# A change to a kernel

A Trainium2 kernel in raw Bass. Each change is traced through the code before it is run; then its result is given, and at the end why.

## The inputs

From the reference program:

~~~python
D_MODEL = 1024
BATCH = 1
SEQ = 512
DEPTH = 2
CHUNK = 64
HGRN_BLOCK = 16
SB_BLOCK = 128
N_EVEN = (DEPTH + 1) // 2
N_ODD = DEPTH // 2
A_HEADS = 4
A_DK = 128
A_DV = 128
A_QK = A_HEADS * A_DK
A_V = A_HEADS * A_DV
B_HEADS = 4
B_HD = 128
B_WIDTH = B_HEADS * B_HD
P_EVEN = 2 * A_QK + 2 * A_V + 3 * B_WIDTH
MIX_EVEN = A_V + B_WIDTH
C_HEADS = 8
C_DQK = 64
C_DV = 128
C_QK = C_HEADS * C_DQK
C_V = C_HEADS * C_DV
C_CONV = 4
P_ODD = 2 * C_QK + 2 * C_V + 2 * C_HEADS
FFN_DIM = 2816
FFN_CONV = 3
EPS = 1e-6
DEPTH_2 = 1
HEAD_DIM = 64
N_HEADS = D_MODEL // HEAD_DIM
N_HEADS_A = N_HEADS // 2
N_HEADS_B = N_HEADS - N_HEADS_A
DILATED_CONFIGS = ((128, 1), (512, 4), (2048, 16))
BLOCK = 128
KV_RANK = D_MODEL // 8
IDX_HEADS = 8
IDX_DIM = 64
IDX_SCALE = (IDX_HEADS * IDX_DIM) ** -0.5
TOPK_MAX = 256
D_FF = -(-8 * D_MODEL // (3 * 256)) * 256
D_IN = sum(SPLITS)
_drawn_inputs = setup_inputs
def setup_inputs(seed=0):
    out = dict(first_inputs(seed))
    for name, value in second_inputs(seed + 1).items():
        if name != "x":
            out[name + "_2"] = value
    return out
def setup_inputs(seed=0):
    import zlib
    import numpy as np
    out = dict(_drawn_inputs(seed))
    spreads = {}
    factors = {'norm_mix_g': 4.187,
     'norm_ffn_g': 4.337,
     'hgrn_norm_g': 7.382,
     'odd_conv_b': 7.48,
     'odd_norm_g': 8.0,
     'ffn_conv_b': 5.152,
     'b_ada_2': 3.361,
     'g_attn_2': 3.771,
     'kv_norm_g_2': 8.0,
     'g_ffn_2': 8.0,
     'g_final_2': 2.791}
    for name, (base, spread) in spreads.items():
        noise = np.random.default_rng([zlib.crc32(name.encode()), seed]).standard_normal(out[name].shape)
        drawn = base * np.exp(spread * noise) if base else spread * noise
        out[name] = jnp.asarray(drawn.astype(out[name].dtype))
    for name, factor in factors.items():
        out[name] = (out[name] * factor).astype(out[name].dtype)
    return out
~~~

## The kernel

This version passes the check below. Parts that the changes do not touch are left out, as marked.

~~~python
from contextlib import ExitStack
import numpy as np
import concourse.bass as bass
from concourse import mybir
F32 = mybir.dt.float32
F32R = mybir.dt.float32r
U8 = mybir.dt.uint8
ALU = mybir.AluOpType
ACT = mybir.ActivationFunctionType
ds = bass.ds
P = 128
D = 1024
T = 512
KT = D // P
NTB = T // P
FF = 2816
FT = FF // P
EPS = 1e-6
CHUNK = 1024
RAW = 2
SPL = 4
# ... lines 22 to 26 left out
COLS = [("ada_b", 144), ("norm_mix_g", 16), ("norm_ffn_g", 16), ("hgrn_g", 4),
        ("oconv_w", 32), ("oconv_b", 8), ("onorm_g", 8), ("fconv_w", 132), ("fconv_b", 44),
        ("final_g", 8), ("g_attn", 8), ("kv_g", 1), ("g_ffn", 8), ("g_final", 8), ("eps", 1), ("gate_b", 2)]
COL = {}
NCOL = 0
for _name, _n in COLS:
    COL[_name] = NCOL
    NCOL += _n
PHASES = [("even_in", 28, (9, 9, 5, 5)), ("even_out", 8, (2, 2, 2, 2)), ("ffn0", 44, (11, 11, 11, 11)),
          ("down0", 24, (2, 2, 2, 2)), ("odd_in", 24, (4, 4, 4, 4)), ("odd_out", 8, (2, 2, 2, 2)),
          ("ffn1", 44, (11, 11, 11, 11)), ("down1", 24, (2, 2, 2, 2)), ("idx_in", 6, (2, 2, 1, 1)),
          ("attn_in", 16, (5, 5, 3, 3)), ("attn_out", 8, (2, 2, 2, 2)), ("ffn2", 44, (11, 11, 11, 11)),
          ("down2", 24, (2, 2, 2, 2))]
N0, G0 = {}, {}
NCHUNK = 0
_g = (1, 1, 1, 1)
for _name, _n, _u in PHASES:
    N0[_name], G0[_name] = NCHUNK, _g
    NCHUNK += _n
# ... lines 46 to 52 stand in the diff
BANK_I = [(0, 0), (1, 0), (2, 0), (1, 384)]
BANK_J = [(1, 384), (2, 0), (1, 0), (0, 0)]
def slopes():
    s = 2.0 ** (-8.0 * (np.arange(N_HEADS, dtype=np.float32) + 1.0) / N_HEADS)
    return [float(v) for v in s[0::2]], [float(v) for v in s[1::2]]
SLOPE_A, SLOPE_B = slopes()
PAIR_J = [[(1, 384), (2, 0), (1, 0), (0, 0)], [(4, 384), (2, 256), (4, 0), (3, 0)]]
SCORE_ORDER = [(0, 3), (1, 3), (0, 1), (1, 2), (0, 2), (1, 1), (0, 0), (1, 0)]
# ... lines 61 to 66 stand in the diff
WIDE_OUT = 3
SPREAD_BANK = (2, 1, 2, 1, 2, 3, 1, 2)
SPREAD_AFTER = {2: 1, 3: 2, 4: 3, 6: 4, 7: 5}
CONST = [("ident", 128), ("ones", 128), ("neg_incl", 128), ("neg_ones", 128), ("after", 128),
         ("neg", 128), ("zero", 128), ("dist", 512), ("logmult", 512), ("sel", 1024), ("selcol", 64)]
CST = {}
# ... lines 73 to 77 left out
def constants():
# ... lines 79 to 82 left out
    c[:, CST["ones"]:][:, :128] = 1.0
# ... lines 84 to 90 left out
    mult = (dist >= 0) * ((dist <= 128).astype(int) + (dist % 4 == 0) + (dist % 16 == 0))
# ... lines 92 to 105 left out
class Link:
    def __init__(self, eng, sem):
        self.eng, self.sem, self.n = eng, sem, 0
    def __call__(self, ins):
        ins.then_inc(self.sem, 1)
        self.n = self.n + 1
        self.eng.wait_ge(self.sem, self.n)
# ... lines 113 to 117 left out
def build(nc, x_in, wstream, adastream, c_in, cols_in, const_in, mask_in, gatew_in, wuk_in, wuv_in, out):
    with ExitStack() as ctx:
        def sem(name):
            return ctx.enter_context(nc.semaphore(name))
        def sb(name, shape, dt=F32, where=ctx):
            return where.enter_context(nc.sbuf_tensor(name, shape, dt))
        X = sb("x_res", [P, KT, T])
        raw = sb("w_raw", [P, RAW, CHUNK])
        whi = [sb(f"w_hi{s}", [P, CHUNK], F32R) for s in range(SPL)]
        wlo = [sb(f"w_lo{s}", [P, CHUNK], F32R) for s in range(SPL)]
        ada_raw = sb("ada_raw", [P, ADA_SLOTS, CHUNK])
        cols = sb("cols", [P, NCOL])
        cact = sb("c_act", [P, 2, D])
        modv = sb("modv", [P, 144])
        modsum = sb("mod_sums", [P, 4])
        acol = sb("acol", [P, 64 + KT])
        cst = sb("cst", [P, CST["dist"]])
        masks = sb("masks", [P, NMASK, P], U8)
# ... lines 136 to 141 stand in the diff
        G = [ctx.enter_context(nc.psum_tensor(f"gemm{i}", [P, T], F32)) for i in range(4)]
        M = [ctx.enter_context(nc.psum_tensor(f"mix{i}", [P, T], F32)) for i in range(4)]
        normps = M[2]
        rstdps = M[3]
        def const(name, n=128, rows=P):
            return cst[0:rows, CST[name]:CST[name] + n]
        def col(name, i=0, n=1):
            return cols[:, ds(COL[name] + i, n)]
        with ExitStack() as r:
            Hhi = sb("h_hi", [P, KT, T], F32R, r)
            Hlo = sb("h_lo", [P, KT, T], F32R, r)
# ... lines 153 to 229 left out
        const_in_sem = sem("const_loaded")
        x_loaded = [sem(f"x_loaded{m}") for m in range(4)]
        cols_loaded = sem("cols_loaded")
        mask_loaded = sem("mask_loaded")
        c_loaded = [sem(f"c_loaded{m}") for m in range(2)]
        small_loaded = sem("small_loaded")
        raw_loaded = [sem(f"raw_loaded{i}") for i in range(RAW)]
        ada_first = [sem(f"ada_first{i}") for i in range(KT)]
        ada_loaded = [sem(f"ada_loaded{i}") for i in range(ADA_SLOTS)]
        ada_used = sem("ada_used")
        mod_added = sem("mod_added")
        cact_ready = sem("c_silu")
        w_hi_done = sem("w_hi_done")
        w_split = sem("w_split")
        pe_done = sem("pe_done")
# ... lines 245 to 250 stand in the diff
        rms_ready = sem("rms_ready")
        rstd_ready = sem("rstd_ready")
        rstd_bc = sem("rstd_bcast")
        t_ready = sem("t_tiles")
        hhi_ready = sem("h_hi_tiles")
        h_ready = sem("h_tiles")
        y_ready = sem("ffn_y")
        z_ready = sem("ffn_z")
        phi_ready = sem("ffn_p_hi")
        p_ready = sem("ffn_p_tiles")
        dve_step = sem("dve_step")
        act_step = sem("act_step")
        out_done = sem("out_done")
        S = {}
        def sig(name):
            if name not in S:
                S[name] = sem(name)
            return S[name]
# ... lines 269 to 274 left out
        def _(sp):
            for m in range(2):
                sp.dma_start(X[:, 2 * m:2 * m + 2, :], x_in[:, 2 * m:2 * m + 2, :]).then_inc(x_loaded[m], 16)
            def ada(a, slot):
                sp.wait_ge(ada_used, a - ADA_SLOTS + 1)
                sp.dma_start(ada_raw[:, slot, :], adastream[ds(a, 1)].rearrange("a p n -> p (a n)")).then_inc(ada_loaded[slot], 16)
            def weights(n, slot, wait):
                if wait:
                    sp.wait_ge(w_split, n - RAW + 1)
                sp.dma_start(raw[:, slot, :], wstream[ds(n, 1)].rearrange("a p n -> p (a n)")).then_inc(raw_loaded[slot], 16)
# ... lines 285 to 315 left out
            first = 4 * 45 + 2 * RAW
# ... lines 317 to 326 left out
        def _(pool):
            def split_at(n, it, u, wait):
# ... lines 329 to 335 left out
                pool.tensor_tensor(wlo[s][:], raw[:, u % RAW, :], whi[s][:].bitcast(F32), ALU.subtract).then_inc(w_split, 1)
# ... lines 337 to 346 left out
        def _(pe):
            def three(out_ap, w_h, w_l, r_h, r_l, first, last):
                pe.matmul(out_ap, w_h, r_h, start=first, stop=False)
                pe.matmul(out_ap, w_h, r_l, start=False, stop=False)
                return pe.matmul(out_ap, w_l, r_h, start=False, stop=last)
            def tile_chunk(n, s, bank, uses):
                pe.wait_ge(w_split, n + 1)
                pe.wait_ge(gfree[bank], uses)
                for k in range(KT):
                    mm = three(G[bank][:], whi[s][:, k * P:(k + 1) * P], wlo[s][:, k * P:(k + 1) * P],
                               Hhi[:, k, :], Hlo[:, k, :], k == 0, k == KT - 1)
                mm.then_inc(pe_done, 1)
            def token_body(n, s0, uses, between=None):
                for u in range(4):
                    if u and between is not None:
                        between(u)
                    s = (s0 + u) % SPL
                    pe.wait_ge(w_split, n + u + 1)
                    for j in range(NTB):
                        if u == 0:
                            pe.wait_ge(gfree[j], uses[j])
                        for kk in range(2):
                            k = 2 * u + kk
                            a, b = Hhi[:, k, j * P:(j + 1) * P], Hlo[:, k, j * P:(j + 1) * P]
                            wh, wl = whi[s][:, kk * T:(kk + 1) * T], wlo[s][:, kk * T:(kk + 1) * T]
                            pe.matmul(G[j][:], a, wh, start=(k == 0), stop=False)
                            pe.matmul(G[j][:], a, wl, start=False, stop=False)
# ... lines 374 to 393 stand in the diff
                    for u in range(wide, 4):
                        tile_chunk(N0[phase] + u, (N0[phase] + u) % SPL, u, G0[phase][u])
                    first = 1
                else:
                    first = 0
                if bodies > first:
                    with pe.Fori(first, bodies) as i:
                        for u in range(4):
                            tile_chunk(4 * i + N0[phase] + 4 * done + u, (N0[phase] + u) % SPL, u, i + G0[phase][u] + done)
            def down(phase, p_fill):
                with pe.Fori(0, 2) as i:
                    c = 0
                    for m in range(4):
                        k = 0
                        pe.wait_ge(gfree[m], i + G0[phase][m])
                        for nk in DOWN:
                            pe.wait_ge(w_split, 12 * i + N0[phase] + c + 1)
                            for kk in range(nk):
                                if m == 0:
                                    pe.wait_ge(p_ready, FT * p_fill + k + 1)
                                s = (N0[phase] + c) % SPL
                                mm = three(G[m][:], whi[s][:, kk * P:(kk + 1) * P], wlo[s][:, kk * P:(kk + 1) * P],
                                           Phi[:, k, :], Plo[:, k, :], k == 0, k == FT - 1)
# ... lines 417 to 445 stand in the diff
            def bcast(ps, count, c0=0):
                pe.wait_ge(rstd_ready, count)
                token_rows(ps, c0).then_inc(rstd_bc, 1)
# ... lines 449 to 458 stand in the diff
            pe.wait_ge(sq_added, KT - 1)
            for j in range(NTB):
                mm = pe.matmul(normps[:, j:j + 1], XN[:, 0, j * P:(j + 1) * P], sqacc[:, 0:1], start=j == 0, stop=True, skip_group_check=True)
            mm.then_inc(norm_sum, 1)
# ... lines 463 to 469 stand in the diff
                        pe.wait_ge(gfree[u], G0["even_out"][u])
                    pe.wait_ge(sig("lvl_copied"), 26)
                if h == 1:
# ... lines 473 to 475 left out
                for u in range(2):
                    pe.wait_ge(gfree[u], G0["even_in"][u] + (6 + h if h < 2 else 9))
# ... lines 478 to 482 left out
                if h == 2:
                    pe.wait_ge(sig("stick_evict"), 1)
                    pe.wait_ge(gfree[1], G0["even_in"][1] + 9)
# ... lines 486 to 488 left out
            def stick_r(h, tiles_, done):
# ... lines 490 to 499 left out
                if done:
                    mm.then_inc(sig(done), 1)
# ... lines 502 to 735 left out
            first_tiles("odd_out", FILL["odd_out"], count=WIDE_OUT,
                        before={1: last_squares, 2: turn_sums, 3: turn_inverses, 4: last_spreads})
            for u in range(WIDE_OUT, 4):
                tile_chunk(N0["odd_out"] + u, (N0["odd_out"] + u) % SPL, u, G0["odd_out"][u])
            for u in range(4):
                tile_chunk(4 + N0["odd_out"] + u, (N0["odd_out"] + u) % SPL, u, 1 + G0["odd_out"][u])
# ... lines 742 to 751 stand in the diff
            for c in range(2, 6):
                tile_chunk(N0["idx_in"] + c, (N0["idx_in"] + c) % SPL, c % 4, G0["idx_in"][c % 4] + c // 4)
            def index_logits(h):
                rows = slice(64 * (h % 2), 64 * (h % 2) + 64)
                bk = M if h % 2 else G
                if h == 0:
                    for u in range(4):
                        pe.wait_ge(gfree[u], G0["attn_in"][u])
                if h == 1:
                    pe.wait_ge(sig("wi_ready"), 1)
                    pe.wait_ge(sig("x_normed"), KT)
# ... lines 763 to 779 left out
            mm.then_inc(norm_sum, 1)
# ... lines 781 to 814 left out
            def slot(p, c):
# ... lines 816 to 874 left out
        def _(dve):
            link = Link(dve, dve_step)
            diags = [0]
            inverses_done = [0]
            def product_sum(w, c, start, total):
                dve.tensor_tensor_reduce(w, w, c, 1.0, start, ALU.mult, ALU.add, total).then_inc(ada_used, 1)
            def ada_chunks(q, turn, us, c):
# ... lines 882 to 886 left out
                if us[-1] == 3:
                    dve.wait_ge(ada_used, 4 * q + 4)
                    dve.tensor_tensor(modv[:, ds(4 * q, 4)], modsum[:], cols[:, ds(4 * q + COL["ada_b"], 4)], ALU.add).then_inc(mod_added, 1)
            C1, C2 = cact[:, 0, :], cact[:, 1, :]
            def residual(n, m, bank, gate):
# ... lines 892 to 905 stand in the diff
            def ready(ins):
                ins.then_inc(rstd_ready, 1)
                inverses_done[0] += 1
            def spread():
# ... lines 910 to 951 stand in the diff
                for u, m in ((0, k), (1, KT + k)):
                    product_sum(ada_early[:, 2 * k + u, :], C1, col("ada_b", m), modv[:, m:m + 1])
                dve.wait_ge(ada_used, 2 * k + 2)
                dve.scalar_tensor_tensor(out=acol[:, k:k + 1], in0=modv[:, KT + k:KT + k + 1], scalar=1.0,
                                         in1=col("norm_mix_g", k), op0=ALU.add, op1=ALU.mult).then_inc(sig("first_gain"), 1)
            def first_low(k):
                dve.wait_ge(hhi_ready, k + 1)
                dve.tensor_tensor(Hlo[:, k, :], work[:, k % 4, :], Hhi[:, k, :].bitcast(F32), ALU.subtract).then_inc(h_ready, 1)
            def first_scaled(k):
                dve.tensor_tensor(XN[:, k, :], X[:, k, :], rstdps[:], ALU.mult).then_inc(sig("first_scaled"), 1)
            for m in range(1, KT):
                dve.wait_ge(sq_ready, m + 1)
                if m > 1:
                    dve.wait_ge(sq_added, m - 1)
                dve.tensor_tensor(XN[:, 0, :], XN[:, 0, :], XN[:, m, :], ALU.add).then_inc(sq_added, 1)
# ... lines 967 to 988 left out
            def stick_p(h):
# ... lines 990 to 992 left out
                for b, (part, bank) in enumerate(stick_parts(h)):
                    if h == 2 and b == 2:
                        dve.wait_ge(sig("stick_abs"), 1)
                    ins = dve.scalar_tensor_tensor(out=PP[h % 2][:, part], in0=bank, scalar=0.0, in1=E1[h % 3][:, part],
                                                   op0=ALU.max, op1=ALU.add)
                link(ins)
                for i in range(NTB):
                    o = slice(OFF_I[i], OFF_I[i] + P)
                    ins = dve.tensor_tensor(PP[h % 2][:, o], PP[h % 2][:, o], const("after"), ALU.mult)
# ... lines 1002 to 1060 left out
            dve.reciprocal(rst[:, 0:16], rms[:, 0:16]).then_inc(sig("hgrn_inverse"), 1)
# ... lines 1062 to 1073 left out
            def stick_low(k, src):
                dve.wait_ge(hhi_ready, KT * 1 + k + 1)
                dve.tensor_tensor(Hlo[:, k, :], src, Hhi[:, k, :].bitcast(F32), ALU.subtract).then_inc(h_ready, 1)
# ... lines 1077 to 1087 left out
            stick_low(6, SETS[2][0][:])
            early_ada(8, 1)
            stick_low(7, SETS[3][0][:])
            early_ada(9, 0)
# ... lines 1092 to 1109 stand in the diff
                dve.tensor_tensor(sqacc[:], sqacc[:], sqt[:, m % 2, :], ALU.add).then_inc(sq_added, 1)
            def clear_squares():
                dve.memset(sqacc[:], 0.0).then_inc(sq_added, 1)
            clear_squares()
            residual_tiles("even_out", 1, 16)
            norm(1, 2, col("norm_ffn_g", 0, 8), (24, 32))
            def ffn(phase, f, conv, group=None, turn=0, c=None, groups=11):
                def bodies(begin, end, ada):
                    with dve.Fori(begin, end) as i:
                        for jj in range(2):
                            if ada:
                                ada_chunks(i + group, i + turn, (2 * jj, 2 * jj + 1), c)
                            y = work[:, jj, :]
                            if conv is not None:
                                dve.wait_ge(y_ready, 2 * i + FT * f + jj + 1)
                                dve.scalar_tensor_tensor(out=y[:, 1:T], in0=G[2 * jj][:, 0:T - 1], scalar=cols[:, ds(2 * i + conv + FT + jj, 1)],
                                                         in1=y[:, 1:T], op0=ALU.mult, op1=ALU.add).then_inc(sig("tap"), 1)
                                dve.wait_ge(sig("tap"), 2 * i + FT * f + jj + 1)
                                dve.scalar_tensor_tensor(out=y[:, 2:T], in0=G[2 * jj][:, 0:T - 2], scalar=cols[:, ds(2 * i + conv + jj, 1)],
                                                         in1=y[:, 2:T], op0=ALU.mult, op1=ALU.add).then_inc(gfree[2 * jj], 1)
                            dve.wait_ge(z_ready, 2 * i + FT * f + jj + 1)
                            dve.wait_ge(pe_done, 4 * i + N0[phase] + 2 * jj + 2)
                            dve.tensor_tensor(work[:, 2 + jj, :], y, G[2 * jj + 1][:], ALU.mult).then_inc(gfree[2 * jj + 1], 1)
                            dve.wait_ge(phi_ready, 2 * i + FT * f + jj + 1)
                            dve.tensor_tensor(Plo[:, ds(2 * i + jj, 1), :].rearrange("p a t -> p (a t)"), work[:, 2 + jj, :],
                                              Phi[:, ds(2 * i + jj, 1), :].rearrange("p a t -> p (a t)").bitcast(F32),
                                              ALU.subtract).then_inc(p_ready, 1)
                split = groups if group is not None else 0
# ... lines 1138 to 1141 left out
            def down(phase, r, gate, group=None, turn=0, gain=False):
                clear_squares()
                if gain:
                    dve.memset(work[:, 2, :], 0.0).then_inc(gsq_added, 1)
# ... lines 1146 to 1154 stand in the diff
                        if gain and 4 * i + m < KT - 1:
                            dve.wait_ge(gsq_ready, 4 * i + m + 1)
                            dve.wait_ge(gsq_added, 4 * i + m + 1)
                            dve.tensor_tensor(work[:, 2, :], work[:, 2, :], work[:, m % 2, :], ALU.add).then_inc(gsq_added, 1)
            ffn("ffn0", 0, COL["fconv_w"], 10, 6, C1)
            down("down0", 2, 40, 21, 17)
            norm(2, 3, col("norm_mix_g", 8, 8), (48, 56))
# ... lines 1162 to 1166 left out
            with dve.Fori(0, 2) as i:
                link.inside(i, 8)
                for u in range(4):
                    y = QK[:, ds(4 * i + u, 1), :].rearrange("p a t -> p (a t)")
                    dve.wait_ge(sig("oy"), 4 * i + u + 1)
                    for tap in range(3):
                        ins = dve.scalar_tensor_tensor(out=y[:, tap + 1:T], in0=G[u][:, 0:T - 1 - tap],
# ... lines 1174 to 1177 left out
                        else:
                            ins.then_inc(gfree[u], 1)
            link.left(2, 8)
            dve.wait_ge(sig("gate_copied"), 1)
            dve.tensor_scalar(GF[:], GF[:], cols[0:8, COL["gate_b"] + 1:COL["gate_b"] + 2], None, ALU.add).then_inc(sig("gate_bias"), 1)
# ... lines 1183 to 1189 left out
            dve.tensor_tensor(GE[:], GM, GB[:], ALU.add).then_inc(sig("gate_m"), 1)
# ... lines 1191 to 1247 left out
            def last_variances():
                dve.wait_ge(sig("msum_cols"), 1)
                sums = M[0][:, 0:NTB * PAIR].rearrange("p (j r) -> p j r", r=PAIR)
                low = floor[:].rearrange("p (j r) -> p j r", r=8)
# ... lines 1252 to 1303 left out
            for h in range(8):
# ... lines 1305 to 1307 left out
                for j in range(NTB):
# ... lines 1309 to 1311 left out
                    else:
                        ins = dve.scalar_tensor_tensor(out=SC[:, seg(j)], in0=Z[h % 2][:, seg(j)], scalar=w, in1=SC[:, seg(j)],
# ... lines 1314 to 1342 left out
            def bias(g):
# ... lines 1344 to 1346 left out
                else:
                    for j in range(NTB):
                        ins = dve.scalar_tensor_tensor(out=BI[:, g % 4, seg(j)], in0=DL[:, 384 - P * j:T], scalar=-SLOPE_B[g - 8],
# ... lines 1350 to 1369 left out
            def normalised(p):
# ... lines 1371 to 1373 left out
                dve.tensor_tensor(sqt[:, p % 2, :], G[2][:], rows[:], ALU.mult).then_inc(sig("att_y"), 1)
            def pair_low(k):
                dve.wait_ge(hhi_ready, KT * 7 + k + 1)
                dve.tensor_tensor(Hlo[:, k, :], sqt[:, k % 2, :], Hhi[:, k, :].bitcast(F32), ALU.subtract).then_inc(h_ready, 1)
# ... lines 1378 to 1400 left out
            norm(6, 8, col("g_ffn", 0, 8), (120, 128))
            ffn("ffn2", 2, None)
            down("down2", 6, 136)
            normed_x(7, col("g_final", 0, 8))
        @block.scalar
        def _(act):
# ... lines 1407 to 1423 stand in the diff
            act.dma_start(cact[:, 0, :], c_in[:, 0, :]).then_inc(c_loaded[0], 16)
            for m in range(2, 4):
                act.dma_start(X[:, 2 * m:2 * m + 2, :], x_in[:, 2 * m:2 * m + 2, :]).then_inc(x_loaded[m], 16)
            act.dma_start(cols[:], cols_in).then_inc(cols_loaded, 16)
            act.dma_start(cst[:], const_in[:, 0:CST["dist"]]).then_inc(const_in_sem, 16)
            act.wait_ge(c_loaded[0], 16)
            act.activation(cact[:, 0, :], cact[:, 0, :], ACT.Silu).then_inc(cact_ready, 1)
            for m in range(KT):
                if m % 2 == 0:
                    act.wait_ge(x_loaded[m // 2], 16)
                act.activation(XN[:, m, :], X[:, m, :], ACT.Square).then_inc(sq_ready, 1)
            act.preload_act_table(ACT.Sqrt)
# ... lines 1436 to 1438 left out
            nrm[0] += 1
            act.wait_ge(norm_sum, nrm[0])
            act.activation(rms[:, 0:4], normps[:, 0:4], ACT.Sqrt, bias=col("eps"), scale=1.0 / D).then_inc(rms_ready, 1)
            for k in range(KT):
                act.wait_ge(sig("first_gain"), k + 1)
                act.wait_ge(sig("first_scaled"), k + 1)
                if k >= 4:
                    act.wait_ge(h_ready, k - 3)
                link(act.activation(work[:, k % 4, :], XN[:, k, :], ACT.Identity, scale=acol[:, k:k + 1], bias=modv[:, k:k + 1]))
                act.activation(Hhi[:, k, :], work[:, k % 4, :], ACT.Copy).then_inc(hhi_ready, 1)
            act.wait_ge(c_loaded[1], 16)
            act.activation(cact[:, 1, :], cact[:, 1, :], ACT.Silu).then_inc(cact_ready, 1)
            def empty(c, tile, scale=1.0):
                act.wait_ge(pe_done, N0["even_in"] + c + 1)
                act.activation(PT[:, tile, :], G[c % 4][:], ACT.Copy, scale=scale).then_inc(gfree[c % 4], 1)
            for c in range(8):
                empty(c, 8 + c)
            for u in range(4):
                act.wait_ge(gfree[u], G0["even_in"][u] + 2)
# ... lines 1458 to 1469 left out
            def stick_soft(h):
# ... lines 1471 to 1473 left out
                for b in (2, 0, 1):
                    part, bank = stick_parts(h)[b]
# ... lines 1476 to 1524 left out
            act.activation(rms[:, 0:16], M[1][:, 0:16], ACT.Sqrt, bias=col("eps"), scale=1.0 / P).then_inc(sig("hgrn_rms"), 1)
# ... lines 1526 to 1534 left out
            def stick_high(k, src):
                act.activation(Hhi[:, k, :], src, ACT.Copy).then_inc(hhi_ready, 1)
# ... lines 1537 to 1549 left out
            stick_weights(3)
            act.wait_ge(sig("stick_o"), 3)
            stick_high(6, SETS[2][0][:])
            act.wait_ge(sig("stick_o"), 4)
# ... lines 1554 to 1568 stand in the diff
                with act.Fori(0, 11) as i:
                    for jj in range(2):
                        y = work[:, jj, :]
                        j = 2 * i + jj
                        act.wait_ge(pe_done, 4 * i + N0[phase] + 2 * jj + 1)
                        act.wait_ge(gfree[2 * jj + 1], i + G0[phase][2 * jj + 1])
                        if taps is not None:
                            act.activation(y, G[2 * jj][:], ACT.Identity, bias=cols[:, ds(j + bias, 1)],
                                           scale=cols[:, ds(j + taps + 2 * FT, 1)]).then_inc(y_ready, 1)
                            act.wait_ge(gfree[2 * jj], i + G0[phase][2 * jj] + 1)
                            act.activation(y, y, ACT.Gelu_apprx_tanh).then_inc(z_ready, 1)
                        else:
                            act.activation(y, G[2 * jj][:], ACT.Silu).then_inc(z_ready, 1)
                            act.wait_ge(z_ready, j + FT * f + 1)
                            act.activation(rms[:, 30 + jj:31 + jj], y[:, 0:1], ACT.Copy).then_inc(gfree[2 * jj], 1)
                        act.wait_ge(gfree[2 * jj + 1], i + G0[phase][2 * jj + 1] + 1)
                        act.activation(Phi[:, ds(j, 1), :].rearrange("p a t -> p (a t)"), work[:, 2 + jj, :], ACT.Copy).then_inc(phi_ready, 1)
            ffn("ffn0", 0, COL["fconv_w"], COL["fconv_b"])
            squares(2, "down0")
            act.wait_ge(pe_done, N0["odd_in"])
# ... lines 1589 to 1592 left out
            with act.Fori(0, 2) as i:
                for u in range(4):
                    c = 4 * i + u
                    y = QK[:, ds(c, 1), :].rearrange("p a t -> p (a t)")
                    act.wait_ge(pe_done, c + N0["odd_in"] + 1)
                    act.activation(y, G[u][:], ACT.Identity, bias=cols[:, ds(c + COL["oconv_b"], 1)],
                                   scale=cols[:, ds(c + COL["oconv_w"] + 24, 1)]).then_inc(sig("oy"), 1)
            for u in range(4):
                act.wait_ge(gfree[u], G0["odd_in"][u] + 2)
# ... lines 1602 to 1638 left out
            def early_roots():
                act.wait_ge(sig("mvar"), 1)
                act.activation(GA[0:EARLY_HEADS, :], GB[0:EARLY_HEADS, :], ACT.Sqrt, scale=1.0 / P).then_inc(sig("mrms"), 1)
            def last_roots():
                act.wait_ge(sig("mvar"), 2)
                act.activation(rst[:], floor[:], ACT.Sqrt, scale=1.0 / P).then_inc(sig("mrms"), 1)
            def head_high(h):
                act.wait_ge(sig("mixo"), h + 1)
                act.activation(Hhi[:, h, :], NUM[:, h, :], ACT.Copy).then_inc(hhi_ready, 1)
# ... lines 1648 to 1650 left out
            for h in range(8):
# ... lines 1652 to 1658 left out
                if h == 7:
                    act.preload_act_table(ACT.Sqrt)
# ... lines 1661 to 1666 left out
            head_high(4)
            last_roots()
            for h in range(EARLY_HEADS, 8):
                head_high(h)
# ... lines 1671 to 1689 stand in the diff
                    link(act.activation(sqt[:, 0, :], G[1][:], ACT.Square))
                if c == 4:
                    act.activation(T2[0:64, 4, :], G[0][0:64, :], ACT.Copy)
                    act.activation(T2[64:128, 4, :], G[0][0:64, :], ACT.Copy)
                    act.activation(wirow, G[0][64:72, :], ACT.Copy, scale=IDX_SCALE).then_inc(gfree[0], 1)
                else:
                    act.activation(T2[:, c, :], G[c % 4][:], ACT.Copy).then_inc(gfree[c % 4], 1)
            act.activation(rms[:, 30:31], cols[:, 0:1], ACT.Copy).then_inc(sig("ckv_sq"), 1)
# ... lines 1698 to 1708 left out
            act.wait_ge(norm_sum, nrm[0])
            act.activation(rms[:, 0:4], normps[:, 0:4], ACT.Sqrt, bias=col("eps"), scale=1.0 / P).then_inc(rms_ready, 1)
            def evict(chunk, bank, tile, scale=1.0):
                act.wait_ge(pe_done, N0["attn_in"] + chunk + 1)
                act.activation(T2[:, tile, :], G[bank][:], ACT.Copy, scale=scale).then_inc(gfree[bank], 1)
# ... lines 1714 to 1723 left out
            act.wait_ge(pe_done, N0["attn_in"] + 12)
            for j in range(4):
                act.activation(VA[:, j, :], G[j][:], ACT.Copy).then_inc(gfree[j], 1)
# ... lines 1727 to 1750 left out
            def pair_high(k):
                act.wait_ge(sig("att_y"), k + 1)
                act.activation(Hhi[:, k, :], sqt[:, k % 2, :], ACT.Copy).then_inc(hhi_ready, 1)
# ... lines 1754 to 1766 left out
                copy_turned(p, (4, 5))
            pair_high(7)
            squares(5, "attn_out")
# ... lines 1770 to 1776 stand in the diff
    return w.reshape(8, 128, m, 128).transpose(2, 1, 0, 3).reshape(m, 128, 1024)
def token_chunks(w):
    g = w.shape[1] // 512
    return w.reshape(4, 2, 128, g, 512).transpose(3, 0, 2, 1, 4).reshape(4 * g, 128, 1024)
# ... lines 1781 to 1785 left out
def pair_tiles(w):
    return w.reshape(D, 2, FT, 128).transpose(0, 2, 1, 3).reshape(D, 2 * FF)
def prepare(i):
# ... lines 1789 to 1808 left out
    cols = np.zeros((128, NCOL), np.float32)
# ... lines 1810 to 1843 left out
~~~

## The check

Each version is built for the chip and then run in the instruction-level simulator with its race detector on. The run must end, and the outputs must be finite and agree with the reference within bounds. A version can fail by a data race, a semaphore race, a deadlock, NaN or inf, wrong values, a read of memory that it has not written, or a refusal by the build. The simulator fills memory that was never written with NaN and refuses most reads of bytes that still belong to an earlier tile.

## Change 1, to the kernel above

~~~diff
--- before.py
+++ after.py
@@ -46,7 +46,7 @@
     _g = tuple(a + b for a, b in zip(_g, _u))
 ADA_EARLY = 16
 ADA_SLOTS = 4
-WARM = (2, 4, 4, 14)
+WARM = (1, 1, 2, 14)
 DOWN = (8, 8, 6)
 OFF_I = [0, 512, 1024, 896]
 OFF_J = [896, 1024, 512, 0]
@@ -61,6 +61,7 @@
 PIECES = [((0, 0, 0),), ((0, 1, 0), (0, 3, 384)), ((1, 0, 0),), ((1, 1, 0), (1, 3, 384)), ((0, 2, 0), (1, 2, 256))]
 IDX_SCALE = 512.0 ** -0.5
 GW = 40
+HALF = T // 2
 PAIR = 40
 EARLY_HEADS = 5
 EARLY_ROUNDS = 6
@@ -136,6 +137,7 @@
         sqt = sb("sq_tile", [P, 2, T])
         sqacc = sb("sq_acc", [P, T])
         pgate = sb("pool_gate", [P, 1])
+        eps_sq = sb("eps_sq", [P, 1])
         rms = sb("rms", [P, 32])
         rst = sb("rstd", [P, 32])
         work = sb("work", [P, 4, T])
@@ -245,6 +247,10 @@
         gfree = [sem(f"gemm_free{i}") for i in range(4)]
         sq_ready = sem("sq_tiles")
         sq_added = sem("sq_added")
+        last_half = sem("last_residual_half")
+        sq_half = sem("last_square_half")
+        bc_half = sem("rstd_bcast_half")
+        t_half = sem("first_t_half")
         gsq_ready = sem("gained_squares")
         gsq_added = sem("gained_squares_added")
         norm_sum = sem("norm_sum")
@@ -374,20 +380,29 @@
                             mm = pe.matmul(G[j][:], b, wh, start=False, stop=(k == KT - 1))
                     mm.then_inc(pe_done, 1)
             def first_tiles(phase, fill, count=2, before={}):
+                def low(k):
+                    pe.wait_ge(h_ready, KT * fill + k + 1)
+                    for u in range(count):
+                        s = (N0[phase] + u) % SPL
+                        mm = pe.matmul(G[u][:], whi[s][:, k * P:(k + 1) * P], Hlo[:, k, :], start=False, stop=(k == KT - 1))
+                        if k == KT - 1:
+                            mm.then_inc(pe_done, 1)
                 for u in range(count):
                     pe.wait_ge(gfree[u], G0[phase][u])
                 for k in range(KT):
                     if k in before:
                         before[k]()
-                    pe.wait_ge(h_ready, KT * fill + k + 1)
+                    w = slice(k * P, (k + 1) * P)
+                    pe.wait_ge(hhi_ready, KT * fill + k + 1)
                     for u in range(count):
                         if k == 0 and u % 2 == 0:
                             pe.wait_ge(w_split, N0[phase] + u + 2)
                         s = (N0[phase] + u) % SPL
-                        mm = three(G[u][:], whi[s][:, k * P:(k + 1) * P], wlo[s][:, k * P:(k + 1) * P],
-                                   Hhi[:, k, :], Hlo[:, k, :], k == 0, k == KT - 1)
-                        if k == KT - 1:
-                            mm.then_inc(pe_done, 1)
+                        pe.matmul(G[u][:], whi[s][:, w], Hhi[:, k, :], start=(k == 0), stop=False)
+                        pe.matmul(G[u][:], wlo[s][:, w], Hhi[:, k, :], start=False, stop=False)
+                    if k:
+                        low(k - 1)
+                low(KT - 1)
             def tiles(phase, bodies, done=0, wide=2):
                 if done == 0 and phase in FILL:
                     first_tiles(phase, FILL[phase], wide)
@@ -417,29 +432,35 @@
                                 k += 1
                             mm.then_inc(pe_done, 1)
                             c += 1
-            def keep_warm(n):
+            def keep_warm(n, bank=M[0]):
                 for _ in range(n):
-                    pe.matmul(M[0][:, 0:256], const("ones"), cst[:, 0:256], start=True, stop=True)
-            def partial_sums(c0, tile, first, last):
-                for j in range(NTB):
+                    pe.matmul(bank[:, 0:256], const("ones"), cst[:, 0:256], start=True, stop=True)
+            borders = [0]
+            def partial_sums(c0, tile, first, last, blocks=range(NTB)):
+                for j in blocks:
                     mm = pe.matmul(normps[:, c0 + j:c0 + j + 1], tile[:, j * P:(j + 1) * P], const("ones")[:, 0:1],
                                    start=first and j == 0, stop=last, skip_group_check=True)
                 return mm
             def norm_scale(r):
+                borders[0] += 1
                 pe.wait_ge(sq_added, KT * r + KT - 1)
                 partial_sums(0, sqacc, True, False)
-                keep_warm(WARM[0])
-                pe.wait_ge(sq_ready, KT * (r + 1))
-                mm = partial_sums(0, sqt[:, 1, :], False, True)
+                c0, last = 0, sqt[:, 1, :]
                 if r == 4:
                     pe.wait_ge(gsq_added, KT)
-                    partial_sums(4, work[:, 2, :], False, False)
+                    c0, last = 8, work[:, 1, :]
+                    partial_sums(c0, work[:, 2, :], False, False)
+                keep_warm(WARM[0])
+                pe.wait_ge(sq_half, borders[0])
+                partial_sums(c0, last, False, True, (0, 1))
+                if r == 4:
                     pe.wait_ge(gsq_ready, KT)
-                    mm = partial_sums(4, work[:, 1, :], False, True)
-                mm.then_inc(norm_sum, 1)
-                keep_warm(3 if r == 4 else 1)
-            def token_rows(ps, c0):
-                for j in range(NTB):
+                else:
+                    pe.wait_ge(sq_ready, KT * (r + 1))
+                partial_sums(c0, last, False, True, (2, 3)).then_inc(norm_sum, 1)
+                keep_warm(WARM[1])
+            def token_rows(ps, c0, blocks=range(NTB)):
+                for j in blocks:
                     mm = pe.matmul(ps[:, j * P:(j + 1) * P], rst[:, c0 + j:c0 + j + 1].broadcast_to([P, P]), const("ident"),
                                    start=True, stop=True)
                 return mm
@@ -449,10 +470,16 @@
             bc = [0]
             def norm(r):
                 norm_scale(r)
+                c0 = 8 if r == 4 else 0
                 bc[0] += 1
-                bcast(rstdps, bc[0])
-                if r not in (0, 6):
-                    keep_warm(WARM[2])
+                pe.wait_ge(rstd_ready, bc[0])
+                token_rows(M[0], c0, (0, 1)).then_inc(bc_half, 1)
+                token_rows(rstdps, c0, (2, 3, 0, 1)).then_inc(rstd_bc, 1)
+                if r == 4:
+                    pe.wait_ge(sq_ready, KT * (r + 1))
+                    partial_sums(0, sqt[:, 1, :], False, True).then_inc(norm_sum, 1)
+                elif r != 6:
+                    keep_warm(WARM[2], M[1])
             pe.wait_ge(sig("ones_set"), 1)
             for _ in range(WARM[3]):
                 pe.matmul(M[0][:, 0:256], sqacc[:, 0:P], sqacc[:, 0:256], start=True, stop=True)
@@ -463,7 +490,7 @@
             pe.wait_ge(const_in_sem, 16)
             bc[0] += 1
             bcast(rstdps, bc[0])
-            keep_warm(WARM[2])
+            keep_warm(4)
             def stick_z(h):
                 if h == 0:
                     for u in (2, 3):
@@ -742,10 +769,7 @@
             norm(3)
             tiles("ffn1", 11)
             down("down1", 1)
-            norm_scale(4)
-            bc[0] += 1
-            bcast(rstdps, bc[0] + 1, 8)
-            keep_warm(WARM[2])
+            norm(4)
             first_tiles("idx_in", FILL["idx_in"])
             bc[0] += 1
             bcast(M[1], bc[0])
@@ -892,14 +916,11 @@
                 dve.wait_ge(pe_done, n + 1)
                 dve.scalar_tensor_tensor(out=X[:, ds(m, 1), :].rearrange("p a t -> p (a t)"), in0=G[bank][:], scalar=modv[:, ds(gate + m, 1)],
                                          in1=X[:, ds(m, 1), :].rearrange("p a t -> p (a t)"), op0=ALU.mult, op1=ALU.add).then_inc(gfree[bank], 1)
-            def add_square(r, m, slot, first):
-                dve.wait_ge(sq_ready, m + KT * r + 1)
-                if first:
-                    ins = dve.tensor_copy(sqacc[:], sqt[:, slot, :])
-                else:
-                    dve.wait_ge(sq_added, m + KT * r)
-                    ins = dve.tensor_tensor(sqacc[:], sqacc[:], sqt[:, slot, :], ALU.add)
-                ins.then_inc(sq_added, 1)
+            def last_residual(n, m, bank, gate):
+                dve.wait_ge(pe_done, n + 1)
+                for half, done in ((slice(0, HALF), last_half), (slice(HALF, T), gfree[bank])):
+                    dve.scalar_tensor_tensor(out=X[:, m, half], in0=G[bank][:, half], scalar=modv[:, gate + m:gate + m + 1],
+                                             in1=X[:, m, half], op0=ALU.mult, op1=ALU.add).then_inc(done, 1)
             def inverse_rms(n, src):
                 dve.wait_ge(rms_ready, src)
                 return dve.reciprocal(rst[:, 0:n], rms[:, 0:n])
@@ -910,42 +931,44 @@
                 diags[0] += 1
                 dve.wait_ge(rstd_bc, diags[0])
             rms_n = [0]
+            borders = [0]
+            def border_inverses(c0):
+                borders[0] += 1
+                rms_n[0] += 1
+                dve.wait_ge(rms_ready, rms_n[0])
+                ready(dve.reciprocal(rst[:, c0:c0 + 4], rms[:, c0:c0 + 4]))
+                dve.wait_ge(bc_half, borders[0])
             def norm(r, fill, g, shift_scale, first_gain=None):
-                rms_n[0] += 1
                 a = acol[:, 8 * r:8 * r + 8]
                 dve.wait_ge(mod_added, shift_scale[1] // 4 - 1)
                 link(dve.scalar_tensor_tensor(out=a, in0=modv[:, shift_scale[1]:shift_scale[1] + 8], scalar=1.0, in1=g,
                                               op0=ALU.add, op1=ALU.mult))
-                if first_gain is None:
-                    ready(inverse_rms(4, rms_n[0]))
-                else:
-                    ready(inverse_rms(4, rms_n[0]))
-                    dve.wait_ge(rstd_ready, inverses_done[0])
-                    rms_n[0] += 1
+                if first_gain is not None:
                     link(dve.tensor_tensor(a, a, first_gain, ALU.mult))
-                    link(dve.tensor_tensor(rst[:, 4:8], rst[:, 0:4], rst[:, 0:4], ALU.mult))
-                    dve.tensor_tensor(rst[:, 4:8], rst[:, 4:8], normps[:, 4:8], ALU.mult).then_inc(sig("second_mean"), 1)
-                    dve.wait_ge(rms_ready, rms_n[0])
-                    link(dve.reciprocal(rst[:, 8:12], rms[:, 8:12]))
-                    ready(dve.tensor_tensor(rst[:, 8:12], rst[:, 8:12], rst[:, 0:4], ALU.mult))
-                spread()
-                def scaled(k):
-                    dve.scalar_tensor_tensor(out=work[:, k % 4, :], in0=X[:, k, :], scalar=a[:, k:k + 1], in1=rstdps[:],
-                                             op0=ALU.mult, op1=ALU.mult).then_inc(t_ready, 1)
+                border_inverses(0 if first_gain is None else 8)
+                def scaled(k, part=slice(0, T), done=t_ready, bank=rstdps):
+                    dve.scalar_tensor_tensor(out=work[:, k % 4, part], in0=X[:, k, part], scalar=a[:, k:k + 1], in1=bank[:, part],
+                                             op0=ALU.mult, op1=ALU.mult).then_inc(done, 1)
                 def low(k):
                     dve.wait_ge(hhi_ready, KT * fill + k + 1)
                     b = shift_scale[0] + k
                     dve.scalar_tensor_tensor(out=Hlo[:, k, :], in0=work[:, k % 4, :], scalar=modv[:, b:b + 1],
                                              in1=Hhi[:, k, :].bitcast(F32), op0=ALU.add, op1=ALU.subtract).then_inc(h_ready, 1)
-                scaled(0)
+                scaled(0, slice(0, HALF), t_half, M[0])
+                spread()
+                scaled(0, slice(HALF, T))
                 scaled(1)
                 for k in range(KT):
                     low(k)
                     if k + 2 < KT:
                         scaled(k + 2)
+                if first_gain is not None:
+                    rms_n[0] += 1
+                    ready(inverse_rms(4, rms_n[0]))
             for bank in range(4):
                 dve.memset(rms[:, bank:bank + 1], 0.0).then_inc(gfree[bank], 1)
             dve.memset(sqacc[:], 1.0).then_inc(sig("ones_set"), 1)
+            dve.memset(eps_sq[:], EPS * EPS).then_inc(sig("eps_sq_set"), 1)
             dve.memset(modsum[:], 0.0).then_inc(mod_added, 1)
             def first_modulation(k):
                 dve.wait_ge(ada_first[k], 16)
@@ -1092,18 +1115,22 @@
             early_ada(9, 1)
             def normed_x(r, g, bank=rstdps, done=False):
                 if not done:
-                    rms_n[0] += 1
-                    ready(inverse_rms(4, rms_n[0]))
+                    border_inverses(0)
+                    dve.scalar_tensor_tensor(out=X[:, 0, 0:HALF], in0=X[:, 0, 0:HALF], scalar=g[:, 0:1], in1=M[0][:, 0:HALF],
+                                             op0=ALU.mult, op1=ALU.mult)
                 spread()
-                for k in range(KT):
+                if not done:
+                    dve.scalar_tensor_tensor(out=X[:, 0, HALF:T], in0=X[:, 0, HALF:T], scalar=g[:, 0:1], in1=bank[:, HALF:T],
+                                             op0=ALU.mult, op1=ALU.mult).then_inc(sig("x_normed"), 1)
+                for k in range(0 if done else 1, KT):
                     dve.scalar_tensor_tensor(out=X[:, k, :], in0=X[:, k, :], scalar=g[:, k:k + 1], in1=bank[:],
                                              op0=ALU.mult, op1=ALU.mult).then_inc(sig("x_normed"), 1)
             def residual_tiles(phase, r, gate):
                 dve.wait_ge(mod_added, gate // 4 - 1)
-                for m in range(KT):
+                for m in range(KT - 1):
                     residual(N0[phase] + m, m, m % 4, gate)
-                    if m < KT - 1:
-                        add_square_prev(r, m)
+                    add_square_prev(r, m)
+                last_residual(N0[phase] + KT - 1, KT - 1, 3, gate)
             def add_square_prev(r, m):
                 dve.wait_ge(sq_ready, KT * r + m + 1)
                 dve.wait_ge(sq_added, KT * r + m)
@@ -1146,9 +1173,11 @@
                 dve.wait_ge(mod_added, gate // 4 - 1)
                 for i in range(2):
                     for m in range(4):
-                        residual(12 * i + N0[phase] + 3 * m + 2, 4 * i + m, m, gate)
                         if 4 * i + m < KT - 1:
+                            residual(12 * i + N0[phase] + 3 * m + 2, 4 * i + m, m, gate)
                             add_square_prev(r, 4 * i + m)
+                        else:
+                            last_residual(12 * i + N0[phase] + 3 * m + 2, 4 * i + m, m, gate)
                         if group is not None and 1 <= 4 * i + m <= 4:
                             q = 4 * i + m - 1
                             ada_chunks(q + group, q + turn, range(4), cact[:, (q + group) // 24, :])
@@ -1407,17 +1436,22 @@
             link = Link(act, act_step)
             nrm = [0]
             scaled = [0]
-            def square(m, slot):
-                act.activation(sqt[:, slot, :], X[:, ds(m, 1), :].rearrange("p a t -> p (a t)"), ACT.Square).then_inc(sq_ready, 1)
-            def norm(r, fill, shift, table=None):
+            borders = [0]
+            def roots(c0, bias):
                 nrm[0] += 1
                 act.wait_ge(norm_sum, nrm[0])
-                act.activation(rms[:, 0:4], normps[:, 0:4], ACT.Sqrt, bias=col("eps"), scale=1.0 / D).then_inc(rms_ready, 1)
+                act.activation(rms[:, c0:c0 + 4], normps[:, c0:c0 + 4], ACT.Sqrt, bias=bias, scale=1.0 / D).then_inc(rms_ready, 1)
+            def norm(r, fill, shift, table=None):
+                roots(0, col("eps"))
                 if table is not None:
                     act.preload_act_table(table)
                 high_tiles(shift)
             def high_tiles(shift):
-                for k in range(KT):
+                act.wait_ge(t_half, borders[0])
+                act.activation(Hhi[:, 0, 0:HALF], work[:, 0, 0:HALF], ACT.Identity, bias=modv[:, shift:shift + 1])
+                act.wait_ge(t_ready, scaled[0] + 1)
+                act.activation(Hhi[:, 0, HALF:T], work[:, 0, HALF:T], ACT.Identity, bias=modv[:, shift:shift + 1]).then_inc(hhi_ready, 1)
+                for k in range(1, KT):
                     act.wait_ge(t_ready, scaled[0] + k + 1)
                     act.activation(Hhi[:, k, :], work[:, k % 4, :], ACT.Identity, bias=modv[:, shift + k:shift + k + 1]).then_inc(hhi_ready, 1)
                 scaled[0] += KT
@@ -1554,15 +1588,28 @@
             stick_high(7, SETS[3][0][:])
             def squares(r, phase, gain=None):
                 act.preload_act_table(ACT.Sqrt)
-                with act.Fori(0, 2) as i:
-                    for u in range(4):
-                        act.wait_ge(gfree[u], i + G0[phase][u] + 1)
-                        act.wait_ge(sq_added, 4 * i + KT * r + u - 1)
-                        square(4 * i + u, u % 2)
-                        if gain is not None:
-                            act.wait_ge(gsq_added, 4 * i + u + 1)
-                            act.activation(work[:, u % 2, :], X[:, ds(4 * i + u, 1), :].rearrange("p a t -> p (a t)"), ACT.Square,
-                                           scale=cols[:, ds(4 * i + gain + u, 1)]).then_inc(gsq_ready, 1)
+                if gain is not None:
+                    link(act.activation(gain, col("final_g", 0, 8), ACT.Square))
+                    link(act.activation(gain, gain, ACT.Sqrt, bias=col("eps")))
+                for m in range(KT - 1):
+                    act.wait_ge(gfree[m % 4], m // 4 + G0[phase][m % 4] + 1)
+                    act.wait_ge(sq_added, KT * r + m - 1)
+                    act.activation(sqt[:, m % 2, :], X[:, m, :], ACT.Square).then_inc(sq_ready, 1)
+                    if gain is not None:
+                        act.wait_ge(gsq_added, m + 1)
+                        act.activation(work[:, m % 2, :], X[:, m, :], ACT.Square, scale=gain[:, m:m + 1]).then_inc(gsq_ready, 1)
+                m = KT - 1
+                borders[0] += 1
+                act.wait_ge(sq_added, KT * r + m - 1)
+                if gain is not None:
+                    act.wait_ge(gsq_added, m + 1)
+                for half, there, count, done in ((slice(0, HALF), last_half, borders[0], sq_half),
+                                                 (slice(HALF, T), gfree[3], G0[phase][3] + 2, sq_ready if gain is None else gsq_ready)):
+                    act.wait_ge(there, count)
+                    if gain is None:
+                        act.activation(sqt[:, 1, half], X[:, m, half], ACT.Square).then_inc(done, 1)
+                    else:
+                        act.activation(work[:, 1, half], X[:, m, half], ACT.Square, scale=gain[:, m:m + 1]).then_inc(done, 1)
             squares(1, "even_out")
             norm(1, 2, 24, ACT.Gelu_apprx_tanh)
             def ffn(phase, f, taps, bias):
@@ -1671,19 +1718,16 @@
             squares(3, "odd_out")
             norm(3, 5, 72, ACT.Gelu_apprx_tanh)
             ffn("ffn1", 1, COL["fconv_w"] + 66, COL["fconv_b"] + 22)
-            squares(4, "down1", COL["final_g"])
+            squares(4, "down1", acol[:, 64:72])
             act.wait_ge(pe_done, N0["idx_in"])
             act.dma_start(DL[:], const_in[:, CST["dist"]:CST["dist"] + 1024]).then_inc(small_loaded, 16)
             act.dma_start(wuk[:], wuk_in).then_inc(small_loaded, 16)
             act.dma_start(wuv[:], wuv_in).then_inc(small_loaded, 16)
-            def root():
-                nrm[0] += 1
-                act.wait_ge(norm_sum, nrm[0])
-                act.activation(rms[:, 0:4], normps[:, 0:4], ACT.Sqrt, bias=col("eps"), scale=1.0 / D).then_inc(rms_ready, 1)
-            root()
-            act.wait_ge(sig("second_mean"), 1)
-            act.activation(rms[:, 8:12], rst[:, 4:8], ACT.Sqrt, bias=col("eps"), scale=1.0 / D).then_inc(rms_ready, 1)
+            act.wait_ge(sig("eps_sq_set"), 1)
+            roots(8, eps_sq[:])
+            act.activation(sqt[:, 1, :], X[:, KT - 1, :], ACT.Square).then_inc(sq_ready, 1)
             high_tiles(96)
+            roots(0, col("eps"))
             for c in range(6):
                 act.wait_ge(pe_done, N0["idx_in"] + c + 1)
                 if c == 5:
@@ -1770,7 +1814,7 @@
             norm(5, 8, 120, ACT.Silu)
             ffn("ffn2", 2, None, None)
             squares(6, "down2")
-            root()
+            roots(0, col("eps"))
     return nc
 def tile_chunks(w):
     m = w.shape[1] // 128
~~~

### Trace

1. Hunks in order.
- `WARM` becomes (1, 1, 2, 14), and `HALF` = 256 is new.
- `eps_sq` [P,1] is new.
- Semaphores `last_half`, `sq_half`, `bc_half`, `t_half` are new.
- PE `first_tiles`: hi products wait on `hhi_ready`; lo products are deferred by one k.
- PE `keep_warm`, `partial_sums`, `norm_scale`, `token_rows`, `norm`: last square and spread by halves; M[0] carries a half spread; r = 4 uses normps columns 8:12.
- PE call site for r = 4 becomes `norm(4)`.
- DVE: `last_residual`, `border_inverses`, `norm`, the `eps_sq` memset, `normed_x`, `residual_tiles`, `down`.
- ACT: `roots`, `high_tiles`, `squares`, `acol[:, 64:72]` as gain, and the late square of tile 7 at r = 4.

2. `first_tiles`. For k=0: wait `hhi_ready >= KT*fill+1`, then whi·Hhi with start and wlo·Hhi. k=1 does the same, then `low(0)` waits `h_ready >= KT*fill+1`. At k=7 `low(6)` follows, then `low(7)` with stop and `pe_done` per u. Each product appears once and start precedes all else in its bank. With count 3, u=0 waits `w_split` N0+2 and u=2 waits N0+4, so slots 0..2 are covered. `low` already waits for every h_ready, so the later `tile_chunk` calls are covered.

3. Can the `before` hooks of odd_out deadlock? The old order reached `before[k]` after h_ready k; the new one reaches it after hhi_ready k and h_ready k-1. DVE raises h_ready k only after hhi_ready k, so every wait is weaker or later than before, and no new cycle arises. Could a hook lose a write-after-read order? The bodies of `last_squares`, `turn_sums`, `turn_inverses` and `last_spreads` are left out; the printed lines show no loss.

4. sq counts at border r. The clear makes `sq_added` KT*r, and adds m=0..6 bring it to KT*r+7. ACT at m=7 waits KT*r+6, so the add of m=5 has read sqt slot 1 before it is overwritten. PE waits KT*r+7 for sqacc. ACT's half 0 waits `last_half >= borders`, raised once per border by `last_residual`; half 1 waits `gfree[3] >= G0+2`, raised by the second half alone. The first half raises only `last_half`, so gfree[3] still counts one per tile. PE waits `sq_half` for blocks 0 and 1 (columns 0..255) and `sq_ready` KT*(r+1) for 2 and 3. All agree.

5. r = 4 counts. `gsq_added`: the memset gives 1 and seven adds give 8. ACT at m=7 waits 8, PE waits KT=8. `gsq_ready`: seven, plus the half-1 square, gives 8. work[:, 1] of m=5 was read by the add that raised 7, before m=7 overwrites it. Meanwhile `sq_ready` holds KT*r+7 until the late square of tile 7 makes KT*(r+1), on which PE's second sum waits. sqt slot 1 is free there by the wait of step 4.

6. normps bits at r = 4. `partial_sums(0, sqacc, True, False)` starts at j=0 and clears the bits of M[2]; columns 1..3 and 8..11 find clear bits and overwrite. By the Trainium skill's PSUM page, a matmul without `first_mm` accumulates where the bit is set, so the last sums add, including the late one into 0:4, as nothing starts in M[2] between. Does PE's late write collide with ACT's read of columns 8:12 in that bank? PE waits `rstd_ready`, which follows DVE's reciprocal, `rms_ready` and that read. Ordered. ACT's `roots(0)` waits the second `norm_sum`.

7. Deadlock at r = 4? ACT: roots(8), late square, high_tiles, roots(0). PE: norm_sum, spread, wait for the late square, norm_sum, then first_tiles. DVE: reciprocal, scaled and low tiles, then wait the second `rms_ready`. Each waits only on work issued earlier by the others. PE's `bc` rises by one in norm(4) and one before `bcast(M[1])`, matching two `ready` calls; DVE's `rms_n` rises by two, matching two `roots`.

8. Value of the combined norm. With r1² = 1/(ms+eps), the product of both inverse roots is 1/sqrt(mean(g²x²) + eps·ms + eps²), that is mean(x²(g²+eps)) + eps². Gain = sqrt(g²+eps), by a Square and a Sqrt with bias eps, and bias `eps_sq` = EPS². That matches exactly. `a` is multiplied by `first_gain`, and rst[:, 8:12] feeds `token_rows` through c0 = 8. The second norm reads 0:4 after sqacc and the late square: plain ms, as before.

9. Gain bytes: acol is [P, 72], so 64:72 is in bounds. ACT writes it, with `link` between the two writes and before the scale reads. Whether a left-out line also holds data there cannot be told. `eps_sq` is memset on DVE with `eps_sq_set`, which ACT awaits.

10. M[0] as half spread. PE writes keep_warm, then tokens 0 and 1, raising `bc_half`; DVE's `border_inverses` waits it and DVE then reads M[0][:, 0:256]. PE then writes M[3], M[2] or M[1], not M[0]. Does PE return to M[0] while DVE reads? The half read precedes `t_half`, ACT's `hhi_ready`, and so first_tiles; the next border's keep_warm comes later still. At r = 6 nothing printed writes M[0] afterwards. The moved keep_warm on M[1] has earlier readers in left-out stretches, but the printed path to the border runs through their outputs.

11. M[3] against DVE: the second half waits `spread()`, that is rstd_bc, raised after all four blocks. So no read meets a write.

12. high_tiles: half 0 waits `t_half >= borders`; half 1 waits `t_ready >= scaled+1`, raised only by DVE's second half. t_ready still counts eight per norm. Only half 1 raises `hhi_ready`; half 0 lies ahead of it on ACT. The skill calls that queue strict FIFO, and a matmul reading Hhi[:, 0, :] waits the later increment. The T2 writes of chunk 4 already signal through their last instruction only in the passing version. DVE's `low(0)` reads both halves after hhi_ready, hence after t_half and t_ready.

13. work slots: scaled(0) writes work[:, 0] after `bc_half`, following PE's reads of work[:, 1] and [:, 2]. scaled(1) and (2) also come later. scaled(k+2) overwrites the slot of k-2 after low(k), as before.

14. `normed_x`, final case: X[:, 0, 0:256] from M[0], the rest from M[3] with one `x_normed`, then k = 1..7, total KT. With done, all eight from M[1]. The halves are disjoint, so nothing is scaled twice. The unsignalled half precedes the signalled one on DVE.

15. `last_residual` gets integer gate and m; `down` uses a Python range. Added space is one [P,1] column, and the semaphores rise by four net. Operands are legal: one PSUM input per DVE instruction, [P,1] pointer scalars and bias.

16. Weighing: no count disagrees and no access on the printed lines is unordered. The riskiest new access is DVE's read of M[0] while PE goes on spreading, closed by `dve.wait_ge(bc_half, borders[0])` and PE's move to other banks. Remaining doubt lies in acol[:, 64:72] and the odd_out hooks, both hidden. A pass is forecast.

Verdict before the run: it passes the check (chance of passing: 84 in 100).

### Result

The version passed the check. It also gave the right result on a Trainium2 chip.

## Why change 1 passed

A near version failed with a data race:

~~~text
PsumBankConflict: PSUM bank conflict (core 0): Activation READ(mix2) and the earlier PE WRITE(mix2) both use PSUM bank 6, partitions 0-31, and nothing orders them: the earlier instruction is PE instruction #1179 and engine Activation is only synchronized with PE instructions through #1177.
Prior Instruction I-2005 :  PE Matmult out=[dt.float32@mix2_set+3:[[512, 128], [1, 1]]] in=[dt.float32@cst_set+128:[[896, 128], [1, 1]], dt.float32@sq_tile_set+896:[[1024, 128], [1, 128]]] start_tensor_calc=False stop_tensor_calc=True tile_size=(128, 128) tile_position=(0, 0)  update:S[norm_sum]++1
[cut]
~~~

From that version to this one (the hunks that bear on the fault; 4 others are left out):

~~~diff
--- before.py
+++ after.py
@@ -250,7 +250,4 @@
         last_half = sem("last_residual_half")
         sq_half = sem("last_square_half")
-        sum_half = sem("norm_sum_half")
-        rms_half = sem("rms_half")
-        rstd_half = sem("rstd_half")
         bc_half = sem("rstd_bcast_half")
         t_half = sem("first_t_half")
@@ -452,5 +453,5 @@
                 keep_warm(WARM[0])
                 pe.wait_ge(sq_half, borders[0])
-                partial_sums(c0, last, False, True, (0, 1)).then_inc(sum_half, 1)
+                partial_sums(c0, last, False, True, (0, 1))
                 if r == 4:
                     pe.wait_ge(gsq_ready, KT)
@@ -471,14 +472,13 @@
                 norm_scale(r)
                 c0 = 8 if r == 4 else 0
-                pe.wait_ge(rstd_half, borders[0])
-                token_rows(rstdps, c0, (0, 1)).then_inc(bc_half, 1)
                 bc[0] += 1
                 pe.wait_ge(rstd_ready, bc[0])
-                token_rows(rstdps, c0, (2, 3)).then_inc(rstd_bc, 1)
+                token_rows(M[0], c0, (0, 1)).then_inc(bc_half, 1)
+                token_rows(rstdps, c0, (2, 3, 0, 1)).then_inc(rstd_bc, 1)
                 if r == 4:
                     pe.wait_ge(sq_ready, KT * (r + 1))
                     partial_sums(0, sqt[:, 1, :], False, True).then_inc(norm_sum, 1)
                 elif r != 6:
-                    keep_warm(WARM[2])
+                    keep_warm(WARM[2], M[1])
             pe.wait_ge(sig("ones_set"), 1)
             for _ in range(WARM[3]):
@@ -933,11 +933,9 @@
             rms_n = [0]
             borders = [0]
-            def half_inverses(c0):
+            def border_inverses(c0):
                 borders[0] += 1
-                dve.wait_ge(rms_half, borders[0])
-                dve.reciprocal(rst[:, c0:c0 + 2], rms[:, c0:c0 + 2]).then_inc(rstd_half, 1)
                 rms_n[0] += 1
                 dve.wait_ge(rms_ready, rms_n[0])
-                ready(dve.reciprocal(rst[:, c0 + 2:c0 + 4], rms[:, c0 + 2:c0 + 4]))
+                ready(dve.reciprocal(rst[:, c0:c0 + 4], rms[:, c0:c0 + 4]))
                 dve.wait_ge(bc_half, borders[0])
             def norm(r, fill, g, shift_scale, first_gain=None):
@@ -948,7 +946,7 @@
                 if first_gain is not None:
                     link(dve.tensor_tensor(a, a, first_gain, ALU.mult))
-                half_inverses(0 if first_gain is None else 8)
-                def scaled(k, part=slice(0, T), done=t_ready):
-                    dve.scalar_tensor_tensor(out=work[:, k % 4, part], in0=X[:, k, part], scalar=a[:, k:k + 1], in1=rstdps[:, part],
+                border_inverses(0 if first_gain is None else 8)
+                def scaled(k, part=slice(0, T), done=t_ready, bank=rstdps):
+                    dve.scalar_tensor_tensor(out=work[:, k % 4, part], in0=X[:, k, part], scalar=a[:, k:k + 1], in1=bank[:, part],
                                              op0=ALU.mult, op1=ALU.mult).then_inc(done, 1)
                 def low(k):
@@ -957,5 +955,5 @@
                     dve.scalar_tensor_tensor(out=Hlo[:, k, :], in0=work[:, k % 4, :], scalar=modv[:, b:b + 1],
                                              in1=Hhi[:, k, :].bitcast(F32), op0=ALU.add, op1=ALU.subtract).then_inc(h_ready, 1)
-                scaled(0, slice(0, HALF), t_half)
+                scaled(0, slice(0, HALF), t_half, M[0])
                 spread()
                 scaled(0, slice(HALF, T))
@@ -1118,6 +1116,6 @@
             def normed_x(r, g, bank=rstdps, done=False):
                 if not done:
-                    half_inverses(0)
-                    dve.scalar_tensor_tensor(out=X[:, 0, 0:HALF], in0=X[:, 0, 0:HALF], scalar=g[:, 0:1], in1=bank[:, 0:HALF],
+                    border_inverses(0)
+                    dve.scalar_tensor_tensor(out=X[:, 0, 0:HALF], in0=X[:, 0, 0:HALF], scalar=g[:, 0:1], in1=M[0][:, 0:HALF],
                                              op0=ALU.mult, op1=ALU.mult)
                 spread()
@@ -1440,13 +1438,10 @@
             scaled = [0]
             borders = [0]
-            def half_roots(c0, bias):
-                borders[0] += 1
-                act.wait_ge(sum_half, borders[0])
-                act.activation(rms[:, c0:c0 + 2], normps[:, c0:c0 + 2], ACT.Sqrt, bias=bias, scale=1.0 / D).then_inc(rms_half, 1)
+            def roots(c0, bias):
                 nrm[0] += 1
                 act.wait_ge(norm_sum, nrm[0])
-                act.activation(rms[:, c0 + 2:c0 + 4], normps[:, c0 + 2:c0 + 4], ACT.Sqrt, bias=bias, scale=1.0 / D).then_inc(rms_ready, 1)
+                act.activation(rms[:, c0:c0 + 4], normps[:, c0:c0 + 4], ACT.Sqrt, bias=bias, scale=1.0 / D).then_inc(rms_ready, 1)
             def norm(r, fill, shift, table=None):
-                half_roots(0, col("eps"))
+                roots(0, col("eps"))
                 if table is not None:
                     act.preload_act_table(table)
@@ -1729,10 +1725,8 @@
             act.dma_start(wuv[:], wuv_in).then_inc(small_loaded, 16)
             act.wait_ge(sig("eps_sq_set"), 1)
-            half_roots(8, eps_sq[:])
+            roots(8, eps_sq[:])
             act.activation(sqt[:, 1, :], X[:, KT - 1, :], ACT.Square).then_inc(sq_ready, 1)
             high_tiles(96)
-            nrm[0] += 1
-            act.wait_ge(norm_sum, nrm[0])
-            act.activation(rms[:, 0:4], normps[:, 0:4], ACT.Sqrt, bias=col("eps"), scale=1.0 / D).then_inc(rms_ready, 1)
+            roots(0, col("eps"))
             for c in range(6):
                 act.wait_ge(pe_done, N0["idx_in"] + c + 1)
@@ -1821,5 +1815,5 @@
             ffn("ffn2", 2, None, None)
             squares(6, "down2")
-            half_roots(0, col("eps"))
+            roots(0, col("eps"))
     return nc
 def tile_chunks(w):
~~~

The place most easily broken is bank reuse between the two halves of the border sums. The halves share M[2] (`normps = M[2]`), so an ACT read of columns 0 and 1 meets PE's writes of columns 2 and 3.

The near version did that. `half_roots` waited on `sum_half`, raised after blocks `(0, 1)`, and read `normps[:, c0:c0 + 2]`. The message shows PE's write at `mix2_set+3` from `sq_tile_set+896` (slot 1, block 3), carrying `norm_sum`, as #1179. Activation was synchronized only through #1177, likely the matmul that raised `sum_half`. Disjoint columns do not help: the PSUM page says another address in the same bank and quadrant still collides.

Here `roots` waits `act.wait_ge(norm_sum, nrm[0])`, and at each border `partial_sums(c0, last, False, True, (2, 3)).then_inc(norm_sum, 1)` raises that count on the last matmul of the group (at r = 4 the late sum of tile 7 raises it once more, for `roots(0, col("eps"))`); matmuls complete in program order. ACT then reads four columns at once.

The near version also let DVE read the first half of M[3] after `bc_half` while PE wrote blocks `(2, 3)` there. The printed part of the message does not name that pair. Here the early half lies in M[0]: `token_rows(M[0], c0, (0, 1)).then_inc(bc_half, 1)`, and M[3] is read only after `rstd_bc`.

The trace in hindsight. The forecast was right. Steps 10 and 11 decided the M[0]/M[3] side, closing DVE's half read by its separate bank and by `spread()`. Step 4 had the sums right, but the M[2] read by ACT was tested only at r = 4, in step 6; for the other borders the wait on `norm_sum` was not named as the guard, though the near version shows that it is one. Steps 3, 9 and 10 left doubts on unprinted lines: the odd_out hooks, `acol[:, 64:72]` and earlier readers of M[1]. The pass shows none of them fails this check.

To carry over. When a reduction or broadcast is split into halves so that another engine can start early, check that the half being read lies in a different PSUM bank or quadrant from the half still being written, or that the reader waits for the last write to the bank, or that the writer waits for the read before it goes on writing there.
